# A change to a kernel

A Trainium2 kernel in raw Bass. Each change is traced through the code before it is run; then its result is given, and at the end why.

## The inputs

From the reference program:

~~~python
D_MODEL = 1024
BATCH = 1
SEQ = 256
DEPTH = 2
CTX_LEN = 256
GRID_W = 64
HEAD_DIM = 64
AXIS_DIM = HEAD_DIM // 2
ATTN_WIDTH = D_MODEL // 2
N_Q_HEADS = ATTN_WIDTH // HEAD_DIM
N_KV_HEADS = N_Q_HEADS // 4
KV_WIDTH = N_KV_HEADS * HEAD_DIM
FOURIER_WIDTH = D_MODEL // 4
FOURIER_GROUP = 64
N_FOURIER_GROUPS = FOURIER_WIDTH // FOURIER_GROUP
GMLP_WIDTH = D_MODEL // 4
GMLP_HEAD = 64
N_GMLP_HEADS = GMLP_WIDTH // GMLP_HEAD
CHUNK = 128
Q_BLOCK = 128
MIX_WIDTH = ATTN_WIDTH + FOURIER_WIDTH + GMLP_WIDTH
IN_WIDTH = ATTN_WIDTH + 2 * KV_WIDTH + FOURIER_WIDTH + 2 * GMLP_WIDTH
SPLITS = [ATTN_WIDTH, ATTN_WIDTH + KV_WIDTH, ATTN_WIDTH + 2 * KV_WIDTH,
          ATTN_WIDTH + 2 * KV_WIDTH + FOURIER_WIDTH,
          ATTN_WIDTH + 2 * KV_WIDTH + FOURIER_WIDTH + GMLP_WIDTH]
D_FF = 4 * D_MODEL
ROPE_THETA = 10000.0
EPS = 1e-6
MOBA_HEADS = 4
DIFF_HEADS = 4
DSA_HEADS = 4
DIFF_V_DIM = 2 * HEAD_DIM
IDX_HEADS = 8
IDX_DIM = 64
MOBA_BLOCK = 256
MOBA_TOPK = 3
def setup_inputs(seed=0):
    out = dict(first_inputs(seed))
    for name, value in second_inputs(seed + 1).items():
        if name != "x":
            out[name + "_2"] = value
    return out
def setup_inputs(seed=0):
    import zlib
    import numpy as np
    out = dict(_drawn_inputs(seed))
    spreads = {}
    factors = {'norm1_g': 5.821,
     'norm2_g': 3.144,
     'q_norm_g': 8.0,
     'k_norm_g': 8.0,
     'gmlp_v_g': 8.0,
     'b_spatial': 8.0,
     'q_norm_g_2': 11.096,
     'k_norm_g_2': 10.555,
     'diff_lambda_2': 3.998,
     'diff_subln_g_2': 8.0,
     'ffn_norm_g_2': 7.93}
    for name, (base, spread) in spreads.items():
        noise = np.random.default_rng([zlib.crc32(name.encode()), seed]).standard_normal(out[name].shape)
        drawn = base * np.exp(spread * noise) if base else spread * noise
        out[name] = __import__('jax').numpy.asarray(drawn.astype(out[name].dtype))
    for name, factor in factors.items():
        out[name] = (out[name] * factor).astype(out[name].dtype)
    return out
~~~

## The kernel

This version passes the check below. Parts that the changes do not touch are left out, as marked.

~~~python
from contextlib import ExitStack
import numpy as np
import concourse.bass as bass
from concourse import mybir
F32 = mybir.dt.float32
F32R = mybir.dt.float32r
BF16 = mybir.dt.bfloat16
ALU = mybir.AluOpType
ACT = mybir.ActivationFunctionType
AX = mybir.AxisListType
P = 128
D = 1024
KT = D // P
NT = 256
TT = NT // P
DH = 64
# ... lines 17 to 22 left out
W = 512
# ... lines 24 to 31 left out
CTX, X = 0, 1
# ... lines 33 to 35 left out
CONSTS = dict(ident=P, sel_c=2, dft_n=TT * 2 * NT, dft_c=P, dft_s=P, cos1=TT * DH, sin1=TT * DH, cos2=TT * DH, sin2=TT * DH,
              mask=NT, sel_b=2 * P)
FIRST_CONSTS = P + 2
# ... lines 39 to 69 left out
    def put(self, name, key):
        self.now[name] = self.now.get(name, 0) + 1
        self.value[name, key] = self.now[name]
    def at(self, name, key):
        return self.value[name, key] if self.final else self.value.get((name, key), 1)
def tiles(ap, k):
    return ap.rearrange("p (k n) -> p k n", k=k)
def heads_of(ap):
    return ap.rearrange("p t (h d) -> p t h d", d=DH)
def build(nc, A, consts, out, n):
    top = ExitStack()
    with top:
# ... lines 82 to 92 left out
        const = sb("const", [P, sum(CONSTS.values())])
        cols, at = {}, 0
# ... lines 95 to 181 left out
        bank = [pair_bank[:, i, :] for i in range(2)]
# ... lines 183 to 189 left out
        multiplied = sem("multiplied")
        tile_full = sem("tile_full")
        drained = sem("drained")
        consts_in = sem("consts_in")
        consts2_in = sem("consts2_in")
# ... lines 195 to 207 left out
        ada_turned = sem("ada_turned")
        mod_ready = sem("mod_ready")
# ... lines 210 to 216 left out
        norm_lo = sem("norm_lo")
# ... lines 218 to 255 left out
        diff_squares = sem("diff_squares")
        stored = sem("stored")
        act_order = sem("act_order")
        dve_order = sem("dve_order")
        block = top.enter_context(nc.Block())
        BLOCKS1 = (("kvf", K1), ("q", Q1), ("ug", U1))
# ... lines 262 to 270 stand in the diff
                1: [("dft", 0, CTX, 1), ("first", 0, 4), ("gate", 0, 4, 6, CTX), ("ada", 0, 5, 7)],
                2: [("second", 0, 4), ("fmix", 0, CTX), ("head_sq", 0, 5), ("gate", 0, 4, 6, X), ("gate", 0, 5, 7, CTX)],
                3: [("qturn", 0, 4, 5), ("first", 0, 5), ("gate", 0, 5, 7, X), ("ada", 0, 8, 6)],
                4: [("second", 0, 5), ("dft", 0, X, 0), ("gelu_in", 0, CTX), ("turn", 0, 8, 6), ("ada", 0, 9, 7)],
                5: [("dft", 0, X, 1), ("gelu_tanh", 0, CTX), ("turn", 0, 9, 7), ("ada", 0, 6, 6)],
                6: [("qturn", 0, 5, 5), ("gelu_v", 0, CTX), ("turn", 0, 6, 6), ("ada", 0, 7, 7)],
                7: [("fmix", 0, X), ("gelu_u", 0, CTX), ("gelu_norm", 0, CTX), ("turn", 0, 7, 7), ("ada", 1, 2, 6)],
                8: [("wsp", 0), ("gelu_in", 0, X), ("turn", 1, 2, 6), ("ada", 1, 3, 7)],
                9: [("spat", 0, CTX), ("gelu_tanh", 0, X), ("turn", 1, 3, 7), ("ada", 1, 0, 6)],
                10: [("gmix", 0, CTX), ("gelu_v", 0, X), ("turn", 1, 0, 6), ("ada", 1, 1, 7)],
                11: [("gelu_u", 0, X), ("gelu_norm", 0, X), ("turn", 1, 1, 7)],
                12: [("spat", 0, X), ("ahead", 0)],
                13: [("gmix", 0, X), ("ahead", 1)], 14: [("ahead", 2)], 15: [("ahead", 3)]},
            ("mlp1", 0): {1: [("ada", 0, 10, 7)], 3: [("gate", 0, 10, 7, CTX)], 4: [("gate", 0, 10, 7, X)],
                          5: [("ada", 0, 11, 7)], 7: [("gate", 0, 11, 7, CTX)], 8: [("gate", 0, 11, 7, X)]},
            ("rows1", 1): {9: [("unit", 1, 2)], 10: [("unit", 1, 3), ("qturn", 1, 2, 0)], 11: [("qturn", 1, 3, 1)]},
# ... lines 287 to 296 left out
        FILL2 = {
# ... lines 298 to 309 left out
            14: [("turn", 5), ("drain", 3, 0), ("weigh", 2), ("drain", 3, 1), ("score", 3)],
# ... lines 311 to 317 left out
            22: [("drain", 5, 0), ("turn", 8), ("drain", 5, 1), ("score", 8), ("gather", 5), ("search", 0, 3)],
# ... lines 319 to 334 left out
            at_, i = early_at[x]
            FILL["mlp1", at_].setdefault(i, []).append(("early", x))
        GATES = (4, 5, 10, 11)
        HALVES = {0: 2, 1: 1}
        def streams_of(l):
# ... lines 340 to 345 stand in the diff
                m = 2 * l
                if l:
                    ph.norm1(m, l, 0, (CTX, X))
                ph.rows1(l)
                ph.attend(l)
                ph.down("out1", l, 1, KT, tiles_of(l), m + 1)
                ph.norm1(m + 1, l, 1, streams_of(l))
                for h in range(HALVES[l]):
                    ph.up1(l, h)
                    ph.down("mlp1", l, h, FF1 // P // HALVES[l], tiles_of(l), m + 2 if h == HALVES[l] - 1 else None)
            for l in range(DEPTH):
# ... lines 357 to 359 left out
                ph.down("out2", l, 0, KT, (2, 3), m + 1)
# ... lines 361 to 447 left out
        def units2(l):
            out_ = []
            for name, c, p0, g, q in (("dq", DQ, 4, 2, 1), ("dq", DQ + 256, 6, 2, 1), ("dk", DK, 8, 3, 0), ("dk", DK + 256, 10, 3, 0),
# ... lines 451 to 456 left out
                out_.append(dict(
# ... lines 458 to 460 left out
                    turn=[ikdup[:, t].rearrange("p h d -> p (h d)") for t in range(TT)] if one else
# ... lines 462 to 494 left out
        def rows2_pieces(l, s):
            src = A["w_in_2"][l].rearrange("(k p) n -> p k n", p=P)
# ... lines 497 to 510 left out
        def rows2_blocks():
            shape = dict(mv_ik=(256 + IN2 - IK, (3, 3, 2)), sv=(256, (4, 4)))
            return [(j, name, c, *shape.get(name, (W, (2, 2, 2, 2)))) for j, (name, c) in enumerate(BLOCKS2)]
        class Phases:
            def __init__(self, eng):
                self.e, self.i = eng, 0
            def extras(self, stage, l, step):
                for what, *args in FILL.get((stage, l), {}).get(step, ()):
                    if what == "ada":
                        self.ada(*args)
                    elif what == "turn":
                        self.turn_mod(*args)
                    elif what == "gate":
                        self.gate_rows(*args)
                    elif what == "params":
# ... lines 526 to 533 stand in the diff
                        self.split(*args)
                    elif what == "unit":
                        self.unit(*args)
                    elif what == "head_sq":
                        self.late_squares(*args)
                    elif what == "qturn":
                        self.query_turn(*args)
                    elif what == "dft":
                        self.dft(*args)
                    elif what == "fmix":
                        self.fourier_mix(*args)
                    elif what == "wsp":
                        self.spatial_turn(*args)
                    elif what == "gelu_in":
                        self.gelu_first(*args)
# ... lines 549 to 554 left out
                    elif what == "first":
                        self.unit_first(*args)
                    elif what == "second":
                        self.unit_second(*args)
                    elif what == "ahead":
                        self.ahead(*args)
                    elif what == "gelu_norm":
                        self.gelu_last(*args)
                    elif what == "spat":
                        self.spatial_mix(*args)
                    else:
                        self.gated_turn(*args)
            def start(self):
                self.extras("start", 0, 0)
                self.extras("start", 0, 1)
            def ada(self, l, b, bk): pass
            def turn_mod(self, l, b, bk): pass
# ... lines 572 to 578 stand in the diff
            def late_squares(self, l, r): pass
            def query_turn(self, l, r, bk): pass
            def dft(self, l, s, i): pass
            def fourier_mix(self, l, s): pass
            def spatial_turn(self, l): pass
            def gelu_first(self, l, s): pass
# ... lines 585 to 603 left out
            def extras2(self, table, l, step):
                for what, *args in table.get(step, ()):
# ... lines 606 to 617 left out
                    elif what == "drain":
                        self.drain2(l, *args)
# ... lines 620 to 657 left out
        class Sync(Phases):
            def put(self, kind, used, src_of):
                e, r = self.e, self.i % RAW
                if self.i >= RAW:
                    freed(e, self.i - RAW)
                for dst, src in src_of(raw[:, r, :]):
                    e.dma_start(dst, src).then_inc(raw_loaded[r], 16)
                    n.put(f"raw_loaded{r}", self.i)
                n.slots.append((kind, used))
                self.known_low(self.i - BEHIND)
                self.i += 1
# ... lines 669 to 677 left out
            def put2(self, kind, l, s):
                nk, wd, parts = rows2_pieces(l, s)
                self.put(kind, nk * wd, lambda r: [(tiles(r[:, 0:nk * wd], nk)[:, :, cs], x) for cs, x in parts])
# ... lines 681 to 683 left out
            def start(self):
                e = self.e
                e.dma_start(const[:, 0:FIRST_CONSTS], consts[:, 0:FIRST_CONSTS]).then_inc(consts_in, 16)
                self.extras("start", 0, 0)
                e.dma_start(residual[:, 0:TT, :], A["ctx"][0].rearrange("(t p) n -> p t n", p=P)).then_inc(ctx_in, 16)
                e.dma_start(residual[:, TT:, :], A["x"][0].rearrange("(t p) n -> p t n", p=P)).then_inc(x_in, 16)
                self.extras("start", 0, 1)
            def ada(self, l, b, bk):
# ... lines 692 to 705 stand in the diff
                k0 = h * nk if key == "mlp1" else 0
                for j, (ch, k) in enumerate(kslots(key, l, nk)):
                    self.put("w", 1024, lambda r: [(tiles(r, 2), src[:, k0 + k:k0 + k + 2, ch * W:(ch + 1) * W])])
                    if key == "mlp1":
                        self.extras("mlp1", l, 32 * h + 16 + j if l == 0 else 32 + j)
            def up1(self, l, h):
                src = A["w_mlp1"][l].rearrange("(k p) n -> p k n", p=P)
                npair = FF1 // 256 // HALVES[l]
                for j in range(npair):
                    for q in range(2):
                        c = (h * npair + j) * 256
                        self.put("w", 1024, lambda r: [(tiles(r, 4), src[:, 4 * q:4 * q + 4, c:c + 256])])
                        self.extras("mlp1", l, 32 * h + 2 * j + q)
# ... lines 719 to 727 left out
            def up2(self, l):
                for j in range(FF2 // 256):
                    for w in ("w_gate_2", "w_up_2"):
                        src = A[w][l].rearrange("(k p) n -> p k n", p=P)
                        for q in range(2):
                            self.put("w", 1024, lambda r: [(tiles(r, 4), src[:, 4 * q:4 * q + 4, j * 256:(j + 1) * 256])])
            def finish(self):
                for ch in range(2):
                    for t in range(TT):
                        self.e.wait_ge(residual_new, n.at("residual_new", ("mlp2", DEPTH - 1, 0, ch, 2 + t)))
                        self.e.dma_start(out[0][t * P:(t + 1) * P, ch * W:(ch + 1) * W],
                                         residual[:, 2 + t, ch * W:(ch + 1) * W]).then_inc(stored, 16)
                self.e.wait_ge(stored, 4 * 16)
        class Pool(Phases):
# ... lines 742 to 754 left out
            def late_params(self):
                e = self.e
                e.wait_ge(ada_turned, n.at("ada_turned", (0, 1)))
                for l in range(DEPTH):
                    at_ = 0
                    for k, w in (("q_norm_g", DH), ("k_norm_g", DH), ("gmlp_v_g", 256)):
                        e.dma_start(gains1[:, l, at_:at_ + w], A[k][l:l + 1, :].broadcast_to([P, w])).then_inc(late_params_in, 16)
                        at_ += w
                    e.dma_start(b_sp[:, l], A["b_spatial"][l].rearrange("h p -> p h"), allow_slow_non_contiguous=True).then_inc(late_params_in, 16)
                self.load_spatial(0)
            def second_params(self):
                e = self.e
                e.wait_ge(residual_new, n.at("residual_new", ("mlp1", 1, 0, 1, 3)))
                for l in range(DEPTH):
                    for i, k in enumerate(("q_norm_g_2", "k_norm_g_2")):
                        e.dma_start(gains2[:, l, :, i, :], A[k][l:l + 1].broadcast_to([P, 3, DH])).then_inc(params2_in, 16)
                    e.dma_start(tiles(lam_in[:, l], 4), A["diff_lambda_2"][l:l + 1].broadcast_to([P, 4, DH])).then_inc(params2_in, 16)
                    e.dma_start(sub_g[:, l:l + 1], A["diff_subln_g_2"][l:l + 1, :].rearrange("l p -> p l"), allow_slow_non_contiguous=True).then_inc(params2_in, 16)
            def load_spatial(self, l):
                self.e.dma_start(w_sp[:], A["w_spatial"][l].rearrange("h p q -> p h q")).then_inc(w_sp_in, 16)
# ... lines 775 to 780 left out
            def ada(self, l, b, bk):
                if b in GATES:
                    before = self.gate_before.get(bk)
                    if before is not None:
                        self.e.wait_ge(mod_ready, n.at("mod_ready", before))
                    self.e.dma_start(gate_bias[:, bk % 2, :], A["b_ada"][l:l + 1, b * W:(b + 1) * W].broadcast_to([P, W])).then_inc(gate_bias_in[bk % 2], 16)
# ... lines 787 to 808 left out
            def load_g(self, m):
# ... lines 810 to 813 left out
                self.e.dma_start(g_rows[:, which, :], A[k][l:l + 1, :].broadcast_to([P, D])).then_inc(g_rows_in[which], 16)
# ... lines 815 to 822 left out
            def rows1(self, l):
# ... lines 824 to 858 left out
        class Splitting(Phases):
            lead, more = LEAD, 0
            def step(self):
                self.split(self.i + self.lead)
                self.i += 1
            def further(self):
                for _ in range(self.more):
# ... lines 866 to 875 stand in the diff
            def early(self, x):
                self.step()
            def attend(self, l):
                self.steps = steps1(l)
                last = len(self.steps) - 1
                self.pre(self.steps[0], 0)
                for j, st in enumerate(self.steps):
                    self.extras("attend", l, j - 1)
                    self.body(st, j)
                self.extras("attend", l, last)
                self.post(self.steps[last], last)
        class Scalar(Splitting):
# ... lines 888 to 892 left out
            def split(self, i):
# ... lines 894 to 905 left out
            def start(self):
                e = self.e
                for i, src in enumerate((A["c_ctx"], A["c"][0])):
                    e.dma_start(cond_rows[KT * i:KT * (i + 1), :], src.rearrange("(k p) -> k p", p=P)).then_inc(cond_in, 16)
                for l in range(DEPTH):
                    e.dma_start(param_rows[6 * KT * l:6 * KT * (l + 1), :], A["b_ada"][l].rearrange("(j p) -> j p", p=P)).then_inc(params_in, 16)
                for i, k in enumerate(("norm1_g", "norm2_g")):
                    r0 = 6 * KT * DEPTH + i * DEPTH * KT
                    e.dma_start(param_rows[r0:r0 + DEPTH * KT, :], A[k].rearrange("l (k p) -> (l k) p", p=P)).then_inc(params_in, 16)
                e.wait_ge(turned, n.at("turned", "cond"))
                nc.scalar.activation(cond_raw[:], bank[1][:, 0:2 * KT].rearrange("p (s k) -> p k s", s=2), ACT.Exp, scale=-1.0).then_inc(cond_exp, 1)
# ... lines 917 to 922 left out
            def ada(self, l, b, bk):
                super().ada(l, b, bk)
# ... lines 925 to 927 left out
            def square(self, m, g, ch, key):
                if key is not None:
                    self.e.wait_ge(residual_new, n.at("residual_new", key))
                if n.now.get("x_squares", 0):
                    self.e.wait_ge(x_squares, n.now["x_squares"])
                nc.scalar.activation(junk[:], residual[:, g, ch * W:(ch + 1) * W], ACT.Square,
                                     accum_out=stat[:, m, g, ch:ch + 1]).then_inc(x_squares, 1)
# ... lines 935 to 942 stand in the diff
                        self.e.wait_ge(wide_ready, n.at("wide_ready", (m, s, k)))
                        nc.scalar.copy(act_hi[:, k, s * NT:(s + 1) * NT], wide[:, (2 * k + s) % 4, :]).then_inc(norm_hi, 1)
                        n.put("norm_hi", (m, s, k))
            def norm2(self, m, l, which):
                for j in range(4):
                    self.e.wait_ge(xn_turned, n.at("xn_turned", (m, j)))
                    nc.scalar.copy(act_hi[:, 2 * j:2 * j + 2, NT:], tiles(bank[j % 3][:], 2)).then_inc(norm_hi, 1)
                    n.put("norm_hi", (m, j))
            def turn_out(self, u, b):
                self.e.wait_ge(turned, n.at("turned", u["key"]))
                w = u["out"].shape[1]
                src = tiles(bank[b][:, 0:w * NT], w)
                if u["scale"] is None:
                    nc.scalar.copy(u["out"], src).then_inc(turned_out, 1)
                else:
                    nc.scalar.mul(u["out"], src, u["scale"]).then_inc(turned_out, 1)
# ... lines 959 to 961 left out
                    self.e.wait_ge(tile_full, n.at("tile_full", key))
                else:
                    self.e.wait_ge(multiplied, n.at("multiplied", key))
            def rows1(self, l):
                us = units1(l)
# ... lines 967 to 973 stand in the diff
                                self.turn_out(u, u["r"] % 2)
                    for g in (0, 1, 2, 3) if name == "kvf" else gs:
                        self.full(("rows1", l, j, g))
                        for u in us[:2] if name == "kvf" else us[2:4] if name == "q" else ():
                            if u["s"] == g // 2:
                                self.head_square(u, g % 2, heads_of(bank[3 + g][:, u["c"]:u["c"] + u["n"] * DH].unsqueeze(1))[:, 0])
                        wd = 256 if g not in gs else W
                        nc.scalar.copy(proj1[:, g, c:c + wd], bank[3 + g][:, 0:wd]).then_inc(drained, 1)
                        n.put("drained", ("rows1", l, j, g))
# ... lines 983 to 998 left out
            def mix_out(self, key, b, k, c):
                self.e.wait_ge(mix_full, n.at("mix_full", key))
                nc.scalar.copy(act_hi[:, k:k + 2, c:c + NT], tiles(b, 2)).then_inc(mix_hi, 1)
                n.put("mix_hi", key)
            def spatial_turn(self, l):
                self.e.wait_ge(turned, n.at("turned", ("w_sp", l)))
                nc.scalar.copy(w_sp_t[:], tiles(bank[5][:], 4)).then_inc(turned_out, 1)
# ... lines 1006 to 1024 left out
            def out_(self, st, j):
# ... lines 1026 to 1029 left out
                nc.scalar.copy(act_hi[:, k:k + 2, c:c + NT], tiles(bank[b][:], 2)).then_inc(mix_hi, 1)
# ... lines 1031 to 1033 left out
            def body(self, st, j):
                e, key, w = self.e, st["key"], st["keys"]
                for a in range(2):
# ... lines 1037 to 1039 left out
                    nc.scalar.copy(probs_t1[:, j % 2, a, 0:w, :], tiles(bank[2 + a][:, 0:w * P], w)).then_inc(prob_t, 1)
# ... lines 1041 to 1049 left out
            def weigh(self, st, j):
# ... lines 1051 to 1054 left out
                nc.scalar.copy(mix_of(j)[:, 0:w, :], tiles(bank[6][:, 0:w * P], w)).then_inc(prob_t, 1)
# ... lines 1056 to 1066 left out
            def diff_turn(self, l, t):
                self.e.wait_ge(mix_full, n.at("mix_full", ("diff", l, t)))
                nc.scalar.mul(act_hi[:, 2 + 2 * t:4 + 2 * t, 0:NT], tiles(bank[7][:], 2), sub_g[:, l:l + 1]).then_inc(mix_hi, 1)
# ... lines 1070 to 1107 left out
            def drain2(self, l, j, t):
                us = units2(l)
                _, name, c, wd, _ = rows2_blocks()[j]
                b = rows2_bank(j, t)
                self.full(("rows2", l, j, t))
                for u in us:
                    if u["block"] == name and u["normed"]:
                        if t == 0 and u["r"] > 1:
                            self.e.wait_ge(rows_ready, n.at("rows_ready", us[u["r"] - 2]["key"]))
# ... lines 1117 to 1120 left out
                if name == "mv_ik":
                    nc.scalar.copy(proj2[:, t, IK:IN2], b[:, 256:wd])
                    nc.scalar.copy(proj2[:, t, MV:MV + 256], b[:, 0:256]).then_inc(drained, 1)
                elif name == "iq":
                    nc.scalar.copy(proj2[:, t, c:c + wd].rearrange("p (i a d) -> p a i d", a=2, d=DH),
                                   b[:, 0:wd].rearrange("p (a i d) -> p a i d", a=2, d=DH)).then_inc(drained, 1)
                else:
                    nc.scalar.copy(proj2[:, t, c:c + wd], b[:, 0:wd]).then_inc(drained, 1)
                n.put("drained", ("rows2", l, j, t))
# ... lines 1130 to 1136 left out
            def logits(self, l, g):
                t, _, count = LOGITS[g]
                wd = (t + 1) * P * count
# ... lines 1140 to 1142 left out
                nc.scalar.activation(relu_t[:, g % 2, 0:wd], bank[2][:, 0:wd], ACT.Relu).then_inc(logit_relu, 1)
                n.put("logit_relu", (l, g))
            def up2(self, l):
                e = self.e
                for j in range(FF2 // 256):
# ... lines 1148 to 1158 left out
                    nc.scalar.copy(hid2_hi[:, 2 * j:2 * j + 2, :], tiles(fb2[:, j % 2, :], 2)).then_inc(gate_hi, 1)
                    n.put("gate_hi", (l, j))
        class Vector(Splitting):
# ... lines 1162 to 1165 left out
            def split(self, i):
# ... lines 1167 to 1173 left out
            def start(self):
# ... lines 1175 to 1179 left out
                nc.vector.tensor_tensor(cond[:, :, 0:2], bank[1][:, 0:2 * KT].rearrange("p (s k) -> p k s", s=2), cond_raw[:],
                                        ALU.mult).then_inc(cond_ready, 1)
                super().start()
            def params_turn(self, l):
                self.e.wait_ge(turned, n.at("turned", "params"))
                nc.vector.tensor_copy(bias_cols[:], tiles(bank[0][:, 0:6 * KT * DEPTH], DEPTH))
                self.order(nc.vector.tensor_copy(norm_g[:], bank[0][:, 6 * KT * DEPTH:P].rearrange("p (i l k) -> p l i k", i=2, l=DEPTH)))
            def first_xnorm(self, l):
                gs = [2 * s + t for s in (CTX, X) for t in range(TT)]
# ... lines 1189 to 1196 stand in the diff
                                        bias_cols[:, l, 4 * b:4 * b + 4].unsqueeze(2).broadcast_to([P, 4, 2]), ALU.add).then_inc(mod_ready, 1)
                n.put("mod_ready", ("turn", l, b))
            def gate_rows(self, l, b, bk, s):
                self.e.wait_ge(gate_bias_in[bk % 2], 16 * n.at(f"gate_bias_in{bk % 2}", (l, b)))
                self.e.wait_ge(ada_turned, n.at("ada_turned", ("gate", l, b, s)))
                c = (b % 2) * W
                nc.vector.tensor_tensor(gate_b[:, s, c:c + W], bank[bk][:], gate_bias[:, bk % 2, :], ALU.add).then_inc(mod_ready, 1)
                n.put("mod_ready", ("gate", l, b, s))
# ... lines 1205 to 1210 left out
            def norm1(self, m, l, which, streams):
                gs = [2 * s + t for s in streams for t in range(TT)]
# ... lines 1213 to 1217 left out
            def xnorm(self, m, gs):
# ... lines 1219 to 1222 left out
            def norm_part(self, m, l, which, streams, k0, k1):
                e = self.e
                for b in (24 * which + k0) // 4, (24 * which + 8 + k0) // 4, (24 * which + k1 - 1) // 4, (24 * which + 8 + k1 - 1) // 4:
                    e.wait_ge(mod_ready, n.at("mod_ready", ("turn", l, b)))
                sc = mod[:, 24 * which + 8 + k0:24 * which + 8 + k1, :]
                msc = mscale[:, which, k0:k1]
                self.order(nc.vector.tensor_scalar(msc, sc, 1.0, None, ALU.add))
                self.order(nc.vector.tensor_tensor(msc, msc, norm_g[:, l, which, k0:k1].unsqueeze(2).broadcast_to([P, k1 - k0, 2]), ALU.mult))
                def low(k):
                    for s in streams:
                        e.wait_ge(norm_hi, n.at("norm_hi", (m, s, k)))
                        nc.vector.tensor_tensor(act_lo[:, k, s * NT:(s + 1) * NT], wide[:, (2 * k + s) % 4, :],
                                                act_hi[:, k, s * NT:(s + 1) * NT].bitcast(F32), ALU.subtract).then_inc(norm_lo, 1)
                        n.put("norm_lo", (m, s, k))
                for k in range(k0, k1):
                    for s in streams:
                        if k % 2 == 0:
                            e.wait_ge(xn_turned, n.at("xn_turned", (m, s, k // 2)))
                        if k >= 2:
                            e.wait_ge(norm_lo, n.at("norm_lo", (m, s, k - 2)))
                        b = norm_bank(m, len(streams) * (k // 2) + streams.index(s))
                        nc.vector.tensor_scalar(wide[:, (2 * k + s) % 4, :], b[:, (k % 2) * NT:(k % 2 + 1) * NT],
                                                mscale[:, which, k, s:s + 1], mod[:, 24 * which + k, s:s + 1], ALU.mult, ALU.add).then_inc(wide_ready, 1)
                        n.put("wide_ready", (m, s, k))
                    if k > k0:
                        low(k - 1)
                low(k1 - 1)
            def norm2(self, m, l, which):
# ... lines 1251 to 1260 left out
                for j in range(4):
                    e.wait_ge(norm_hi, n.at("norm_hi", (m, j)))
                    nc.vector.tensor_tensor(act_lo[:, 2 * j:2 * j + 2, NT:], tiles(bank[j % 3][:], 2),
                                            act_hi[:, 2 * j:2 * j + 2, NT:].bitcast(F32), ALU.subtract).then_inc(norm_lo, 1)
# ... lines 1265 to 1291 left out
            def first_half(self, u, drained_keys):
# ... lines 1293 to 1301 left out
                for k in drained_keys:
                    e.wait_ge(drained, n.at("drained", k))
                x, t1, t2, sin, wd = u["x"], scratch_of(u, "a"), scratch_of(u, "b"), u["sin"], DH // u["axes"] // 2
# ... lines 1305 to 1314 left out
                else:
                    for t in range(TT):
                        xv, tv = (v[:, t].rearrange("p h (a b w) -> p h a b w", b=2, w=wd) for v in (x, t2))
                        sv = sin[:, t].rearrange("p (a b w) -> p a b w", b=2, w=wd)
                        for half in range(2):
                            ins = nc.vector.tensor_tensor(tv[:, :, :, half], xv[:, :, :, 1 - half],
                                                          sv[:, :, half].unsqueeze(1).broadcast_to([P, heads, 2, wd]), ALU.mult)
# ... lines 1322 to 1329 left out
                    f = rstd[:, at_:at_ + TT * u["n"]].rearrange("p (t h) -> p t h", t=TT).unsqueeze(3).broadcast_to([P, TT, u["n"], DH])
                for d in u["dst"]:
                    ins = nc.vector.tensor_tensor(d, t1, f, ALU.mult) if u["normed"] else nc.vector.tensor_tensor(d, t1, t2, ALU.add)
                ins.then_inc(rows_ready, 1)
                n.put("rows_ready", u["key"])
            def rows1(self, l):
# ... lines 1336 to 1343 stand in the diff
                            self.e.wait_ge(consts2_in, 16)
                            self.e.wait_ge(late_params_in, 16 * 4 * DEPTH)
                            nc.vector.tensor_copy(mask_b[:], causal(0))
                        self.tables(1, cos_g1, sin_g1, tiles(gains1[:, l, 0:2 * DH], 2))
                    if j in (4, 5):
# ... lines 1349 to 1352 left out
            def unit_first(self, l, r):
                u = units1(l)[r]
                self.first_half(u, [("rows1", l, 0 if r < 2 else 1, 2 * u["s"] + t) for t in range(TT)])
# ... lines 1356 to 1367 left out
            def gelu_first(self, l, s):
                xs, ts = self.gelu_parts(s)
                for t in range(TT):
                    self.e.wait_ge(drained, n.at("drained", ("rows1", l, 2, 2 * s + t)))
# ... lines 1372 to 1451 left out
            def weigh(self, st, j):
                e, key, w = self.e, st["key"], st["keys"] * P
                tot = total[:, 2 * j:2 * j + 2]
                both = probs2[:, j % 2, :, 0:w]
# ... lines 1456 to 1556 left out
            def index_scale(self, l):
                for t in range(TT):
                    self.e.wait_ge(drained, n.at("drained", ("rows2", l, BLOCK2["mv_ik"], t)))
                self.order(nc.vector.tensor_scalar(proj2[:, :, IW:IW + IH], proj2[:, :, IW:IW + IH],
                                                   float(np.float32(IH ** -0.5)), None, ALU.mult))
            def gather(self, l, g):
                t, h0, count = LOGITS[g]
                wd = (t + 1) * P
# ... lines 1565 to 1602 left out
        class Tensor(Phases):
            def three(self, o, a, b, first):
                for i, (x, y) in enumerate(((0, 0), (0, 1), (1, 0))):
                    ins = nc.tensor.matmul(o, a[x], b[y], start=first and i == 0, stop=True, skip_group_check=True)
                return ins
            def take(self, k):
                if n.slots[self.i][0] == "known":
                    r = self.i % RAW
                    self.e.wait_ge(hi_ready, n.at("hi_ready", self.i))
                    self.e.wait_ge(lo_loaded[r], 16 * n.at(f"lo_loaded{r}", self.i))
                else:
                    self.e.wait_ge(lo_ready, n.at("lo_ready", self.i))
                u = n.slots[self.i][1]
                return [tiles(v[:, 0:u], k) for v in (hi_of(self.i), w_lo[:, self.i % RAW, :])]
            def early(self, x):
                self.i += 1
            def took(self, ins, key=None):
                ins.then_inc(multiplied, 1)
                n.put("multiplied", self.i)
                if key is not None:
                    n.value["multiplied", key] = n.now["multiplied"]
                self.i += 1
            def filled(self, ins, key):
                ins.then_inc(tile_full, 1)
                n.put("tile_full", key)
            def start(self):
                e = self.e
                e.wait_ge(consts_in, 16)
                e.wait_ge(cond_in, 32)
                nc.tensor.transpose(bank[1][:, 0:2 * KT], cond_rows[:], ident[0:2 * KT, 0:2 * KT]).then_inc(turned, 1)
                n.put("turned", "cond")
                e.wait_ge(cond_ready, 1)
                super().start()
            def params_turn(self, l):
# ... lines 1637 to 1648 stand in the diff
                if prev is not None:
                    e.wait_ge(mod_ready, n.at("mod_ready", prev))
                for q in range(4):
                    r = self.i % RAW
                    e.wait_ge(raw_loaded[r], 16 * n.at(f"raw_loaded{r}", self.i))
                    for kk in range(2):
                        k = 2 * q + kk
                        j = 32 * (k % 4)
                        ins = nc.tensor.matmul(bank[bk][j:j + 32, :], cond[:, k, :], tiles(raw[:, r, :], 2)[:, kk, :],
                                               start=k < 4, stop=True, skip_group_check=True, tile_position=(0, j))
                    self.took(ins, ("ada", l, b) if q == 3 else None)
                n.value["ada_full", (l, b)] = n.value["multiplied", ("ada", l, b)]
            ada_before = {}
            def keep_busy(self):
                if 7 in self.ada_before:
                    self.e.wait_ge(mod_ready, n.at("mod_ready", self.ada_before[7]))
# ... lines 1665 to 1674 left out
            def gate_rows(self, l, b, bk, s):
                self.e.wait_ge(ada_rows, n.at("ada_rows", (l, b)))
                if s != streams_of(l)[0]:
                    self.e.wait_ge(mod_ready, n.at("mod_ready", ("gate", l, b, streams_of(l)[0])))
# ... lines 1679 to 1682 left out
            def turn_x(self, m, streams, s, j):
                e = self.e
                i = len(streams) * j + streams.index(s)
                for t in range(TT):
                    e.wait_ge(xn_ready, n.at("xn_ready", (m, 2 * s + t)))
                ring = 4 if m % 2 else 3
                if i >= ring:
                    pj, ps = divmod(i - ring, len(streams))
                    e.wait_ge(wide_ready, n.at("wide_ready", (m, streams[ps], 2 * pj + 1)))
                for kk in range(2):
                    k = 2 * j + kk
                    for t in range(TT):
                        ins = nc.tensor.transpose(norm_bank(m, i)[:, (2 * kk + t) * P:(2 * kk + t + 1) * P], xn1[:, 2 * s + t, k * P:(k + 1) * P], ident)
                ins.then_inc(xn_turned, 1)
                n.put("xn_turned", (m, s, j))
            def norm2(self, m, l, which):
# ... lines 1699 to 1702 left out
                for j in range(4):
                    if j == 3:
                        e.wait_ge(norm_lo, n.at("norm_lo", (m, 0)))
                    for kk in range(2):
                        for t in range(TT):
                            ins = nc.tensor.transpose(bank[j % 3][:, (2 * kk + t) * P:(2 * kk + t + 1) * P],
                                                      xn2[:, t, (2 * j + kk) * P:(2 * j + kk + 1) * P], ident)
                    ins.then_inc(xn_turned, 1)
                    n.put("xn_turned", (m, j))
            def act_of(self, k, g):
                return [a[:, k, g * P:(g + 1) * P] for a in (act_hi, act_lo)]
            def rows1(self, l):
                e, m = self.e, 2 * l
                us = units1(l)
                both = (CTX, X)
                if l:
# ... lines 1719 to 1747 stand in the diff
                    ins = nc.tensor.transpose(bank[b][:, i * P:(i + 1) * P], x, ident)
                ins.then_inc(turned, 1)
                n.put("turned", u["key"])
            def query_turn(self, l, r, bk):
                if bk == 5:
                    self.mix_bank()
                self.turn(units1(l)[r], bk)
# ... lines 1755 to 1804 left out
            def attend(self, l):
                self.e.wait_ge(consts2_in, 16)
# ... lines 1807 to 1828 left out
            def pre(self, st, j):
                self.scores(st, j)
                self.e.wait_ge(drained, n.at("drained", ("rows1", st["key"][1], 2, tiles_of(st["key"][1])[-1])))
# ... lines 1832 to 1873 left out
            def mix(self, st, j):
# ... lines 1875 to 1877 left out
                if j % 4 == 0:
                    for t in range(TT):
                        e.wait_ge(drained, n.at("drained", ("rows2", l, BLOCK2["dv" if st["diff"] else "mv_ik" if st["group"] == 2 else "sv"], t)))
# ... lines 1881 to 1908 left out
            def down(self, key, l, h, nk, gs, m):
                e = self.e
                def src(k, g):
# ... lines 1912 to 1920 left out
                def wait_for(k):
# ... lines 1922 to 1930 left out
                    else:
                        for kk in (k, k + 1):
                            e.wait_ge(hidden, n.at("hidden", (l, h, kk if l == 0 else k // 2)))
                slots = kslots(key, l, nk)
                if key == "out2":
                    e.wait_ge(drained, n.at("drained", ("rows2", l, 6, 1)))
                for j, (ch, k) in enumerate(slots):
# ... lines 1938 to 1943 left out
                    for g in gs:
                        b = down_bank(key, gs, ch, g)
                        if key == "out2" and j == start:
                            if (ch, g) in ((0, 3), (1, 2)):
                                e.wait_ge(drained, n.at("drained", ("rows2", l, 7, ch)))
# ... lines 1949 to 1959 left out
            def up1(self, l, h):
# ... lines 1961 to 1963 left out
                for j in range(FF1 // 256 // HALVES[l]):
                    for q in range(2):
# ... lines 1966 to 1972 left out
                        for f in range(2):
# ... lines 1974 to 1979 left out
                            for kk in range(4):
                                k = 4 * q + kk
                                if h == 0 and j == 0 and f == 0:
                                    for s in ss:
                                        e.wait_ge(norm_lo, n.at("norm_lo", (m, s, k)))
# ... lines 1985 to 1990 left out
            def rows2(self, l):
                e, m = self.e, 4 + 2 * l
                self.steps = steps2(l)
                step = 0
                for j, name, c, wd, slots in rows2_blocks():
                    k0 = 0
                    for q, nk in enumerate(slots):
                        w = self.take(nk)
                        for t in range(TT):
                            b = rows2_bank(j, t)
                            if q == 0 and 2 * j + t >= 3:
                                pj, pt = divmod(2 * j + t - 3, 2)
                                e.wait_ge(drained, n.at("drained", ("rows2", l, pj, pt)))
                            for kk in range(nk):
                                k = k0 + kk
                                if j == 0 and t == 0 and kk == 0:
                                    e.wait_ge(norm_lo, n.at("norm_lo", (m, q)))
# ... lines 2008 to 2024 left out
            def logits(self, l, g):
                t, h0, count = LOGITS[g]
                wd = (t + 1) * P
# ... lines 2028 to 2031 left out
                half = DH * (h0 // 4)
# ... lines 2033 to 2038 left out
            def up2(self, l):
                e, m = self.e, 5 + 2 * l
                for j in range(FF2 // 256):
                    for which in range(2):
# ... lines 2043 to 2048 left out
                        if j == 0 or (j == 1 and which == 0):
                            e.wait_ge(norm_lo, n.at("norm_lo", (m, 3)))
# ... lines 2051 to 2073 left out
def kernel(**inputs):
# ... lines 2075 to 2081 left out
    for _ in range(2):
# ... lines 2083 to 2085 left out
        consts = nc.dram_tensor("consts", arrays["consts"].shape, F32, kind="ExternalInput").ap()
# ... lines 2087 to 2090 left out
~~~

## The check

Each version is built for the chip and then run in the instruction-level simulator with its race detector on. The run must end, and the outputs must be finite and agree with the reference within bounds. A version can fail by a data race, a semaphore race, a deadlock, NaN or inf, wrong values, a read of memory that it has not written, or a refusal by the build. The simulator fills memory that was never written with NaN and refuses most reads of bytes that still belong to an earlier tile.

## Change 1, to the kernel above

~~~diff
--- before.py
+++ after.py
@@ -262,9 +262,10 @@
         BLOCKS2 = (("dq", DQ), ("dk", DK), ("iq", IQ), ("mv_ik", IK), ("mqk", MQ), ("sqk", SQ), ("dv", DV), ("sv", SV))
         FILL = {
             ("start", 0): {0: [("ada", 0, 2, 6), ("params", 0)],
-                           1: [("ada", 0, 0, 7), ("xnorm", 0), ("turn", 0, 2, 6), ("turn", 0, 0, 7), ("norm_half", 0, 0),
-                               ("ada", 0, 3, 6), ("ada", 0, 1, 7), ("turn", 0, 3, 6), ("turn", 0, 1, 7), ("split", 16), ("split", 17),
-                               ("split", 18), ("split", 19), ("norm_half", 0, 1)]},
+                           1: [("ada", 0, 0, 7), ("xnorm", 0), ("turn", 0, 2, 6), ("turn", 0, 0, 7), ("norm_part", 0, 2),
+                               ("ada", 0, 3, 6), ("split", 12), ("norm_part", 2, 4), ("turn", 0, 3, 6), ("slot1", 0, 0),
+                               ("ada", 0, 1, 7), ("turn", 0, 1, 7), ("split", 17), ("norm_part", 4, 6), ("split", 18),
+                               ("norm_part", 6, 8), ("split", 19), ("slot1", 0, 1), ("split", 20), ("split", 21)]},
             ("rows1", 0): {9: [("unit", 0, 2)], 10: [("unit", 0, 3), ("qturn", 0, 2, 0)], 11: [("qturn", 0, 3, 1)]},
             ("attend", 0): {
                 0: [("dft", 0, CTX, 0), ("head_sq", 0, 4), ("ada", 0, 4, 6)],
@@ -340,6 +341,7 @@
             return (CTX, X) if l == 0 else (X,)
         def tiles_of(l):
             return (0, 1, 2, 3) if l == 0 else (2, 3)
+        AHEAD1 = {0: 2, 1: 0}
         def program(ph):
             ph.start()
             for l in range(DEPTH):
@@ -526,8 +528,10 @@
                         self.params_turn(*args)
                     elif what == "xnorm":
                         self.first_xnorm(*args)
-                    elif what == "norm_half":
-                        self.norm_half(*args)
+                    elif what == "norm_part":
+                        self.first_norm(*args)
+                    elif what == "slot1":
+                        self.slot1(*args)
                     elif what == "early":
                         self.early(*args)
                     elif what == "split":
@@ -572,7 +576,8 @@
             def gate_rows(self, l, b, bk, s): pass
             def params_turn(self, l): pass
             def first_xnorm(self, l): pass
-            def norm_half(self, l, half): pass
+            def first_norm(self, k0, k1): pass
+            def slot1(self, l, i): pass
             def split(self, i): pass
             def early(self, x): pass
             def unit(self, l, r): pass
@@ -692,14 +697,17 @@
                 src = A["w_ada"][l].rearrange("(k p) n -> p k n", p=P)
                 for q in range(4):
                     self.put("ada", 1024, lambda r: [(tiles(r, 2), src[:, 2 * q:2 * q + 2, b * W:(b + 1) * W])])
+            def slot1(self, l, i):
+                src = A["w_in"][l].rearrange("(k p) n -> p k n", p=P)
+                j, q = divmod(i, 4)
+                c = BLOCKS1[j][1]
+                self.put("w", 1024, lambda r: [(tiles(r, 2), src[:, 2 * q:2 * q + 2, c:c + W])])
             def rows1(self, l):
-                src = A["w_in"][l].rearrange("(k p) n -> p k n", p=P)
-                for j, (name, c) in enumerate(BLOCKS1):
-                    for q in range(4):
-                        self.put("w", 1024, lambda r: [(tiles(r, 2), src[:, 2 * q:2 * q + 2, c:c + W])])
-                        self.extras("rows1", l, 4 * j + q)
-                        if (l, j, q) == (0, 0, 2):
-                            self.e.dma_start(const[:, FIRST_CONSTS:], consts[:, FIRST_CONSTS:]).then_inc(consts2_in, 16)
+                for i in range(AHEAD1[l], 12):
+                    self.slot1(l, i)
+                    self.extras("rows1", l, i)
+                    if (l, i) == (0, 2):
+                        self.e.dma_start(const[:, FIRST_CONSTS:], consts[:, FIRST_CONSTS:]).then_inc(consts2_in, 16)
             def down(self, key, l, h, nk, gs, m):
                 w = {"out1": "w_out", "mlp1": "w_mlp2", "out2": "w_out_2", "mlp2": "w_down_2"}[key]
                 src = A[w][l].rearrange("(k p) n -> p k n", p=P)
@@ -866,10 +874,15 @@
                     self.split(self.i + self.lead)
                     self.lead += 1
             def ada(self, l, b, bk):
-                if (l, b) in ((0, 1), (1, 1), (1, 7)):
+                if (l, b) in ((0, 3), (0, 1), (1, 1), (1, 7)):
                     self.i += 4
                     return
                 for _ in range(4):
+                    self.step()
+            def slot1(self, l, i):
+                if i < AHEAD1[l]:
+                    self.i += 1
+                else:
                     self.step()
             def ahead(self, k):
                 self.split(self.i + k)
@@ -935,8 +948,8 @@
                 n.put("x_squares", (m, g, ch))
             def norm1(self, m, l, which, streams):
                 self.norm_part(m, streams, 0, KT)
-            def norm_half(self, l, half):
-                self.norm_part(0, (CTX, X), half * KT // 2, (half + 1) * KT // 2)
+            def first_norm(self, k0, k1):
+                self.norm_part(0, (CTX, X), k0, k1)
             def norm_part(self, m, streams, k0, k1):
                 for k in range(k0, k1):
                     for s in streams:
@@ -967,7 +980,9 @@
                 gs = tiles_of(l)
                 for j, (name, c) in enumerate(BLOCKS1):
                     for q in range(4):
-                        self.step()
+                        if 4 * j + q < AHEAD1[l]:
+                            continue
+                        self.slot1(l, 4 * j + q)
                         self.extras("rows1", l, 4 * j + q)
                         if j == 1 and q == 2:
                             for u in us[:2]:
@@ -1189,8 +1204,8 @@
                 for g in gs:
                     self.stats(0, g)
                 self.xnorm(0, gs)
-            def norm_half(self, l, half):
-                self.norm_part(0, 0, 0, (CTX, X), half * KT // 2, (half + 1) * KT // 2)
+            def first_norm(self, k0, k1):
+                self.norm_part(0, 0, 0, (CTX, X), k0, k1)
             def turn_mod(self, l, b, bk):
                 self.e.wait_ge(ada_turned, n.at("ada_turned", (l, b)))
                 nc.vector.tensor_tensor(mod[:, 4 * b:4 * b + 4, :], bank[bk][:, 0:8].rearrange("p (j s) -> p j s", s=2),
@@ -1336,8 +1351,8 @@
                 if l == 0:
                     self.e.wait_ge(consts_in, 16)
                     nc.vector.tensor_copy(ident_b[:], ident)
-                for j in range(12):
-                    self.step()
+                for j in range(AHEAD1[l], 12):
+                    self.slot1(l, j)
                     self.extras("rows1", l, j)
                     if j == 3:
                         if l == 0:
@@ -1637,12 +1652,15 @@
                 self.e.wait_ge(params_in, 16 * 4)
                 nc.tensor.transpose(bank[0][:, 0:P], param_rows[:], ident).then_inc(turned, 1)
                 n.put("turned", "params")
-            def norm_half(self, l, half):
-                if half:
-                    return
-                for j in range(2):
+            def first_norm(self, k0, k1):
+                if k0 == 0:
+                    for j in range(2):
+                        for s in (CTX, X):
+                            self.turn_x(0, (CTX, X), s, j)
+                elif k0 == 4:
                     for s in (CTX, X):
-                        self.turn_x(0, (CTX, X), s, j)
+                        self.turn_x(0, (CTX, X), s, 2)
+                    self.turn_x(0, (CTX, X), CTX, 3)
             def ada(self, l, b, bk):
                 e = self.e
                 prev = self.ada_before.get(bk)
@@ -1719,29 +1737,36 @@
                     self.keep_busy()
                 for s in both if l else ():
                     self.turn_x(m, both, s, 0)
-                for j, (name, c) in enumerate(BLOCKS1):
-                    gs = (0, 1, 2, 3) if name == "kvf" else tiles_of(l)
-                    for q in range(4):
-                        if j == 0 and (1 - l) <= q < 3:
-                            for s in both:
-                                self.turn_x(m, both, s, q + 1)
-                        w = self.take(2)
-                        for g in gs:
-                            wd = 256 if g not in tiles_of(l) else W
-                            if q == 0 and j:
-                                e.wait_ge(drained, n.at("drained", ("rows1", l, j - 1, g)))
-                            for kk in range(2):
-                                k = 2 * q + kk
-                                if j == 0 and g % 2 == 0:
-                                    e.wait_ge(norm_lo, n.at("norm_lo", (m, g // 2, k)))
-                                ins = self.three(bank[3 + g][:, 0:wd], self.act_of(k, g), [v[:, kk, 0:wd] for v in w], q == 0 and kk == 0)
-                            if q == 3 and g != gs[-1]:
-                                self.filled(ins, ("rows1", l, j, g))
-                        self.took(ins, ("rows1", l, j, gs[-1]) if q == 3 else None)
-                        self.extras("rows1", l, 4 * j + q)
-                        if j == 1 and q == 2:
-                            for u in us[:2]:
-                                self.turn(u, u["r"] % 2)
+                for i in range(AHEAD1[l], 12):
+                    if l and i < 3:
+                        for s in both:
+                            self.turn_x(m, both, s, i + 1)
+                    self.slot1(l, i)
+                    self.extras("rows1", l, i)
+                    if i == 6:
+                        for u in us[:2]:
+                            self.turn(u, u["r"] % 2)
+            def slot1(self, l, i):
+                e, m = self.e, 2 * l
+                j, q = divmod(i, 4)
+                gs = tiles_of(l) if j else (0, 1, 2, 3)
+                w = self.take(2)
+                for g in gs:
+                    if (l, i, g) == (0, 1, 2):
+                        self.turn_x(0, (CTX, X), X, 3)
+                    if (l, i, g) == (0, 0, 3):
+                        e.wait_ge(mod_ready, n.at("mod_ready", ("turn", 0, 3)))
+                    wd = 256 if g not in tiles_of(l) else W
+                    if q == 0 and j:
+                        e.wait_ge(drained, n.at("drained", ("rows1", l, j - 1, g)))
+                    for kk in range(2):
+                        k = 2 * q + kk
+                        if j == 0 and g % 2 == 0:
+                            e.wait_ge(norm_lo, n.at("norm_lo", (m, g // 2, k)))
+                        ins = self.three(bank[3 + g][:, 0:wd], self.act_of(k, g), [v[:, kk, 0:wd] for v in w], q == 0 and kk == 0)
+                    if q == 3 and g != gs[-1]:
+                        self.filled(ins, ("rows1", l, j, g))
+                self.took(ins, ("rows1", l, j, gs[-1]) if q == 3 else None)
             def turn(self, u, b):
                 self.e.wait_ge(rows_ready, n.at("rows_ready", u["key"]))
                 for i, x in enumerate(u["turn"]):
~~~

### Trace

1. The diff in order.
   - `FILL["start", 0][1]`: `norm_half` becomes four `norm_part` entries. `slot1(0,0)` goes between the `ada` blocks and `slot1(0,1)` after them, with splits 12 and 17 to 21.
   - `AHEAD1 = {0: 2, 1: 0}`, the dispatch and the base stubs are new.
   - Sync: `slot1` loads one raw slot, and `rows1` starts at `AHEAD1[l]`.
   - Splitting: `ada(0,3)` is skipped like `(0,1)`, and `slot1` below `AHEAD1` only advances `i`.
   - Scalar and Vector: `first_norm(k0,k1)` is added and the `rows1` loops change.
   - Tensor: `first_norm` issues turns j=0,1, then j=2 for both streams plus CTX j=3. `slot1` holds the matmuls into `bank[3+g]`, the turn of X j=3, and a `mod_ready` wait.

2. Slot numbering. Sync's order is ada(0,2)=0..3, ada(0,0)=4..7, ada(0,3)=8..11, slot1(0,0)=12, ada(0,1)=13..16, slot1(0,1)=17, then `rows1` i=2..11 = 18..27. Tensor takes in the same order: ada through `took`, `slot1` through `take(2)` and `took`. Scalar and Vector move `i` as 4, 8, 12, 13, 17, 18. All four agree on 18 when `rows1` starts.

3. Is each weight slot split exactly once? The old table skipped i=12..15 and listed 16..19, so `LEAD` is 4. In the new one ada(0,2) splits 4..7 and ada(0,0) splits 8..11, all ada slots. ada(0,3) no longer splits 12..15, so 12 is listed; 13..16 are ada slots. Slots 17..21 are listed. The first `rows1` step, at i=18, splits 22. The last ahead slot is 17. There is no gap and no double. That an ada slot needs no split follows from slots 0..3, which were never split.

4. Does removing the split of ada slots lose a count? For its slots Tensor's `ada` waits on `raw_loaded` only, and `lo_ready` is keyed by slot and on Tensor read only in `take`. The body of `split` is left out; slots 0..3 show that an ada consumer does not need it.

5. Modulation waits. `norm_part(0,2)` and `(2,4)` wait for turns 0 and 2: (0)//4=0, 8//4=2, 3//4=0, 11//4=2. Both stand earlier. Parts (4,6) and (6,8) need turns 1 and 3: 4//4=1, 12//4=3, 7//4=1, 15//4=3. Vector runs turn 3 and then turn 1 before part (4,6). Each is waited through `mod_ready`, so the same-engine read after write is covered.

6. PSUM ring of the turns, with m=0, ring 3 and i=2j+s. i=3 waits `wide_ready` of i=0, (CTX,1), written in part (0,2). i=4 waits (X,1); i=5 waits (CTX,3); i=6 waits (X,3), from part (2,4). i=7, issued in `slot1(0,1)` before g=2, waits (CTX,5) from part (4,6). Every value comes from a Vector part listed before the one that needs the turn. The order of `xn_turned` stays (CTX,2),(X,2),(CTX,3),(X,3).

7. Can part (6,8) on Vector lock against `slot1(0,1)` on Tensor? Vector needs `xn_turned(X,3)`. Before issuing that turn Tensor needs `lo_ready` of 17 (split before part (4,6)), `norm_lo` of CTX for k=2,3 (part (2,4)), and (CTX,5). None depends on part (6,8). Scalar's `split(18)` also stands before its own part (6,8); its raw slot asks only for an older slot to be freed, and Tensor can finish slots up to 16 without part (6,8). The cycle does not form.

8. Part boundaries in `wide`. The index is (2k+s)%4: k=0 uses 0,1; k=1 uses 2,3; k=2 uses 0,1 again after `norm_lo` of k=0. Each part ends with `low(k1-1)`, so at k=2 `norm_lo` for 0 and 1 has been issued. `low` waits `norm_hi`, so Scalar has read `wide` as well. The `mscale` slices are disjoint and pass through `self.order`.

9. Tensor's `slot1(0,0)`, the riskiest access. It writes banks 3, 4, 5, 6. Bank 6 held ada(0,3) and its transposed 8 columns, which Vector reads in `turn_mod` with `.then_inc(mod_ready, 1)`. For g=3 the code has `e.wait_ge(mod_ready, n.at("mod_ready", ("turn", 0, 3)))` before the matmul, so the read is complete. The row copy out of bank 6 precedes that turn through `ada_rows`; those lines are left out, but the turn depends on the rows. Banks 3, 4, 5 have no user in the printed start phase. ada(0,1) between the two slots uses bank 7, with its own wait on turn 0.

10. Does the accumulation survive the gap between slots 12 and 17? `three` sets `start` only for q=0, kk=0. The Trainium skill's PSUM page says `first_mm` clears bits over the 2 KiB bank on the written quadrants only. In between come bank 7 and the norm ring. The old code ran turns j=2,3 while banks 3..6 were accumulating, so the even ring has to lie outside them; its ring length of 3 fits banks 0..2. `slot1(0,1)` continues with `start` false and adds.

11. Operand readiness. `slot1(0,0)` waits `norm_lo` for k=0,1 at g=0 and g=2; g=1 and g=3 share those streams. `slot1(0,1)` waits k=2,3. Slots 18 and 19 wait k=4..7. `norm_lo` implies `norm_hi`.

12. Engine cycle around ada(0,3) and turn 3. Tensor: turns i=0..3, ada(0,3), turn 3, slot 12, ada(0,1). Vector: part (0,2), split 12, part (2,4), turn 3, turn 1. Scalar: part (0,2), ada(0,3), split 12, part (2,4), ada(0,1). Scalar at ada(0,3) may wait for Tensor's slots 8..11, which need turn i=3, which needs (CTX,1) from Vector part (0,2); that part's `low` needs Scalar's part (0,2), already passed. Tensor's slot 12 needs split 12 and turn 3, both before Vector's turn 1. The order is acyclic.

13. The `rows1` remainder. Sync sends `consts2` at i=2, still reached. Scalar's `continue` skips extras at steps 0 and 1, while `FILL["rows1", 0]` has only 9..11. Tensor's `i == 6` equals j=1, q=2. For l=1, `i < 3` turns j=i+1, the same as q<3, and `AHEAD1[1]` is 0, so the layer is unchanged. Block 0 uses all four tiles; later blocks use `tiles_of(l)`, as before. `drained` waits stay at q=0, j>0.

14. Legality and space. No new buffer appears. Matmul widths are still at most 512 fp32, one bank, and operand shapes are unchanged.

15. Forecast: the counts, waits and ring order all close. The riskiest new access is the g=3 matmul of slot 12 into bank 6, closed by the `mod_ready` wait on turn (0,3). Some doubt remains in the left-out bodies of `split`, `freed` and the ada row copy. A pass is expected.

Verdict before the run: it passes the check (chance of passing: 88 in 100).

### Result

The version passed the check.

## Why change 1 passed

A near version failed with a data race:

~~~text
PsumBankConflict: PSUM bank conflict (core 0): DVE READ(bank6) and the earlier PE WRITE(bank6) both use PSUM bank 6, partitions 0-31, and nothing orders them: the earlier instruction is PE instruction #78 and engine DVE is only synchronized with PE instructions through #54.
Prior Instruction I-1332 :  PE Matmult out=[dt.float32@bank6_set:[[512, 128], [1, 512]]] in=[dt.float32r@w_hi_set+2560:[[5120, 128], [1, 512]], dt.float32r@act_lo_set+896:[[4096, 128], [1, 128]]] start_tensor_calc=False stop_tensor_calc=True tile_size=(128, 128) tile_position=(0, 0)  update:S[multiplied]++1
[cut]
~~~

From that version to this one:

~~~diff
--- before.py
+++ after.py
@@ -1755,4 +1755,6 @@
                     if (l, i, g) == (0, 1, 2):
                         self.turn_x(0, (CTX, X), X, 3)
+                    if (l, i, g) == (0, 0, 3):
+                        e.wait_ge(mod_ready, n.at("mod_ready", ("turn", 0, 3)))
                     wd = 256 if g not in tiles_of(l) else W
                     if q == 0 and j:
~~~

The tightest place is bank 6. In the start phase, `("turn", 0, 3, 6)` leaves its eight columns there for Vector to read from `bank[bk][:, 0:8]`, and the next entry, `("slot1", 0, 0)`, makes Tensor write `bank[3 + g]`, which is bank 6 at g=3. The line `e.wait_ge(mod_ready, n.at("mod_ready", ("turn", 0, 3)))` holds that matmul until Vector's read has completed.

The near version lacks only this wait. Its message names a DVE READ of bank 6 and an earlier PE WRITE. The operands fit slot 12: `w_hi_set+2560` is 2×1024+512, and 12 mod 5 is 2 with the row of 5120. `act_lo_set+896` is 512+384, so k=1, g=3. The printed part of the message does not show the reading instruction, but the counts give it. Vector knows PE only through #54, and the write is #78. The difference is 24, which is the number of matmuls in slot 12 (four tiles, two k, three products), so #54 is Tensor's last instruction before slot 12, the end of `("turn", 0, 3, 6)`. The reader is therefore `turn_mod(0, 3, 6)`, and the added line waits for exactly that read.

The message states the rule: both use one bank on partitions 0-31 and nothing orders them. The Trainium skill's PSUM page says that two engines on one bank and quadrant at once raise a collision, whichever columns they touch.

Bank 7 stays clear because `bank[3 + g]` ends at 6. The later turn of X, j=3, waits for `wide_ready` of (CTX, 5), which Vector's part (4, 6) supplies.

The trace in hindsight. Step 9 decided it: it named the g=3 write into bank 6 and the `mod_ready` wait that closes it, exactly the wait whose removal produced the near version's conflict. The recount holds: slots 12 and 17 run ahead, `rows1` takes 18 to 27, and ring turns 3 to 7 wait for (CTX,1), (X,1), (CTX,3), (X,3) and (CTX,5). Steps 3 and 4 rested on the left-out body of `split`, step 7 on that of `freed`, step 9 on the left-out row copy, and step 10 inferred the norm banks from the old code. The passing run settles these doubts for the simulator; no run on the chip is shown.

To carry over. When matmuls are moved ahead into a phase where their PSUM banks still serve other work, find for each bank the last read by another engine and the wait that orders it before the first new write.
